# A change to a kernel

A Trainium2 kernel in raw Bass. Each change is traced through the code before it is run; then its result is given, and at the end why.

## The inputs

From the reference program:

~~~python
D_MODEL = 1024
BATCH = 1
SEQ = 512
DEPTH = 1
N_BRANCH = 4
D_MIX = D_MODEL // N_BRANCH
HEAD_A = 64
H_A = D_MIX // HEAD_A
LORA_W = 32
LORA_A = 32
LORA_V = 32
LORA_G = 64
LNX_EPS = 64e-5
CHUNK = 128
GROUP_B = 64
G_B = D_MIX // GROUP_B
CONV_K = 3
GROUP_D = 16
G_D = D_MIX // GROUP_D
N_STATE = 64
D_FF = 4 * D_MODEL
EPS = 1e-6
LN_EPS = 1e-5
A_COLS = 3 * D_MIX + LORA_W + LORA_A + LORA_G
B_COLS = 2 * D_MIX
C_COLS = 3 * D_MIX
D_COLS = D_MIX
GATE_COLS = N_BRANCH * D_MODEL
OFF_B = A_COLS
OFF_C = OFF_B + B_COLS
OFF_D = OFF_C + C_COLS
OFF_G = OFF_D + D_COLS
N_IN = OFF_G + GATE_COLS
DEPTH_2 = 2
HEAD_DIM = 64
N_HEADS_TOTAL = D_MODEL // HEAD_DIM
N_MEM_HEADS = 4
N_MIX_HEADS = N_HEADS_TOTAL - N_MEM_HEADS
D_MIX_2 = N_MIX_HEADS * HEAD_DIM
D_MEMQ = N_MEM_HEADS * HEAD_DIM
MEM_TOKENS = 256
D_FF_2 = 2816
CONV_WIDTH = 3
ROPE_THETA = 10000.0
Q_BLOCK = 128
DILATED_BRANCHES = ((128, 1), (512, 4), (2048, 16))
N_MIXERS = 2
N_A_LAYERS = (DEPTH_2 + 1) // 2
def setup_inputs(seed=0):
    out = dict(first_inputs(seed))
    for name, value in second_inputs(seed + 1).items():
        if name != "x":
            out[name + "_2"] = value
    return out
def setup_inputs(seed=0):
    import zlib
    import numpy as np
    out = dict(_drawn_inputs(seed))
    spreads = {}
    factors = {'rwkv_w2': 8.0,
     'rwkv_a0': 8.0,
     'rwkv_kk': 2.952,
     'rwkv_ka': 2.771,
     'rwkv_lnx_w': 5.404,
     'rwkv_lnx_b': 8.0,
     'sg_ln_w': 5.601,
     'sg_ln_b': 8.0,
     'sg_bs': 3.898,
     's5_a_re': 64.0,
     's5_a_im': 64.0,
     's5_b_re': 64.0,
     's5_b_im': 64.0,
     's5_c_re': 64.0,
     's5_c_im': 64.0,
     's5_log_dt': 64.0,
     'norm_mem_2': 4.68,
     'conv_b_2': 2.759}
    for name, (base, spread) in spreads.items():
        noise = np.random.default_rng([zlib.crc32(name.encode()), seed]).standard_normal(out[name].shape)
        drawn = base * np.exp(spread * noise) if base else spread * noise
        out[name] = __import__('jax').numpy.asarray(drawn.astype(out[name].dtype))
    for name, factor in factors.items():
        out[name] = (out[name] * factor).astype(out[name].dtype)
    return out
~~~

## The kernel

This version passes the check below. Parts that the changes do not touch are left out, as marked.

~~~python
from contextlib import ExitStack
import numpy as np
import concourse.bass as bass
from concourse import mybir
from concourse.alu_op_type import AluOpType as ALU
F32 = mybir.dt.float32
F32R = mybir.dt.float32r
ACT = mybir.ActivationFunctionType
AX = mybir.AxisListType
P = 128
T = 512
D = 1024
KT = D // P
DM = 256
H_A, HD = 4, 64
C = 32
NCK = T // C
NB = 4
FF_GROUPS = 4096 // D
FF2 = 2816 // P
FF2_GROUPS = [8, 8, 6]
NH, NMH = 12, 4
MT = 256
QB = T // P
S5T = 8
Q = 8
NQ = T // Q
SLOTS, BANKS, ADA = 4, 4, 4
N_FOX, N_DIL = 21, 20
N_KV = 4
EPS, LN_EPS, LNX_EPS = 1e-6, 1e-5, 64e-5
NEG = -1e30
PI = float(np.pi)
PI_IN = 3.1415925
TWO_PI = [6.28125, 0.0019350051879882812, 3.019916e-07]
ROUND = 1.5 * 2.0 ** 23
def mixer_pieces():
    order = [("conv_in", 6), ("sg_in", 4), ("s5_in", 2), ("rwkv_in", 7)]
    order += [("conv_gate", 4), ("conv_out", 1)] * 2
    order += [("sg_gate", 4), ("sg_out", 1), ("sg_gate", 4), ("s5_gate", 4), ("sg_out", 1)]
    order += [("s5_gate", 1), ("s5_out", 1)] * 4
    return order + [("rwkv_gate", 8), ("rwkv_out", 2)]
def vec_columns():
    sizes = [("c", 8), ("ada_b", 48), ("g_mix", 8), ("mu", 7), ("w0", 2), ("a0", 2), ("kk", 2), ("ka", 2), ("rk", 2),
             ("sg_w", 2), ("sg_b", 2), ("conv_w", 6), ("s5_d", 2), ("a_re", 8), ("a_im", 8), ("log_dt", 8),
             ("g_ffn", 8), ("g_final1", 8), ("g_mix2", 16), ("g_mem2", 16), ("g_ffn2", 16), ("b_f", 1),
             ("cw2", 2 * 3 * 44), ("cb2", 2 * 44), ("g_final", 8), ("lnx_w", 64), ("lnx_b", 64)]
    at, cols = 0, {}
    for name, n in sizes:
        cols[name] = (at, n)
        at += n
    return cols, at
VEC, NVEC = vec_columns()
def const_columns():
    sizes = [("ident", 128), ("ones", 128), ("hsum", 128), ("lt", 64), ("gt", 64), ("ge", 64),
             ("stack", 64), ("sum32", 32), ("hm", 2), ("rot", 128)]
    at, cols = 0, {}
    for name, n in sizes:
        cols[name] = (at, n)
        at += n
    return cols, at
CON, NCON = const_columns()
X_DONE = [8 + 8 * FF_GROUPS + 8, 8 + 8 * FF_GROUPS + 8 + 8 + 24]
NP, NMP = NH // 2, NMH // 2
UNITS = [(pair, b, (b + 1) * P, b * (b + 1) // 2 * P) for pair in range(NP) for b in range(QB)] + \
        [(NP + pair, b, MT, 0) for pair in range(NMP) for b in range(QB)]
P_SETS = 3
class Counts:
    def __init__(self):
        self.value = {}
    def next(self, name, by=1):
        self.value[name] = self.value.get(name, 0) + by
        return self.value[name]
def build(nc, A, out):
# ... lines 75 to 80 left out
    with ExitStack() as ctx:
        def sb(name, shape, dt=F32):
            return ctx.enter_context(nc.sbuf_tensor(name, shape, dt))
        sems = {}
        def S(name):
            if name not in sems:
                sems[name] = ctx.enter_context(nc.semaphore(name))
            return sems[name]
# ... lines 89 to 100 left out
        ARENA = 21504
# ... lines 102 to 106 left out
        banks8 = ctx.enter_context(nc.psum_tensor("ps", [P, 8, T], F32))
        ps = [banks8[:, i, :] for i in range(8)]
        PA, PB, PC, PD = ps[4:]
        a_dram = nc.dram_tensor("pair_scores", (H_A, C, NCK, C), F32, kind="Internal").ap()
        t_dram = nc.dram_tensor("pair_inverse", (2, H_A, NCK, C // 2, C), F32, kind="Internal").ap()
        kern_dram = nc.dram_tensor("s5_kernels", (2 * Q - 1, 16, 256), F32, kind="Internal").ap()
        u_dram = nc.dram_tensor("s5_u", (8, 16, 2, Q, NQ), F32, kind="Internal").ap()
        y_dram = nc.dram_tensor("s5_y", (Q, 16, 2, 8, NQ), F32, kind="Internal").ap()
        def V(name, i=0, n=None):
            at, size = VEC[name]
            return vec[:, at + i:at + i + (n or 1)]
        def K(name):
            at, size = CON[name]
            return con[:, at:at + size]
# ... lines 121 to 141 left out
        rw_in = place([("r", (2, T)), ("k", (2, T)), ("v", (2, T)), ("m", (T,)), ("lw", (2, T)), ("a", (2, T)),
                       ("kk", (2, T)), ("cum", (2, T)), ("e", (2, T))], at=base_at)
        rw_bd = place([("ab", (NCK, 64)), ("akT", (NCK, 64)), ("vt", (NCK, 64)), ("rbT", (NCK, 64)),
                       ("rkT", (NCK, 64)), ("tT", (NCK, 64)), ("kt", (NCK, P))], at=base_at)
        rw_sol = place([("as", (C, C)), ("z", (C // 2, C)), ("o", (NCK, 64))],
                       at=max(rw_in["end"], rw_bd["end"]))
# ... lines 148 to 152 left out
        sg_m = place([("z", (4, T)), ("mu", (T,)), ("sq", (2, T)), ("ws", (4, P)), ("bs", (2, P)), ("caus", (P,))],
                     at=base_at + 7 * T)
        sg_m["vt"] = sg_m["sq"].rearrange("p k (n c) -> p k n c", n=QB)
        assert sg_m["end"] <= sol_at
        s5_m = place([("e", (2, S5T, P)), ("toep", (16, Q, 16)), ("g", (2, S5T, P)), ("u_turned", (16, NQ)),
# ... lines 158 to 169 left out
        def gate_room(p):
            if p < 12:
                return work[:, 2 + p % 4, :] if p % 4 < 2 else sol_o[:, T * (p % 4 - 2):T * (p % 4 - 1)]
            if p < 16:
                return late_rooms[p - 12]
            if p < 20 or 24 <= p < 28:
                return arena[:, 2048 + p % 4 * T:2048 + p % 4 * T + T]
            if p < 24:
                return arena[:, sol_at + p % 4 * T:sol_at + p % 4 * T + T] if p < 23 else late_rooms[0]
            return arena[:, 4096 + p % 4 * T:4096 + p % 4 * T + T]
# ... lines 180 to 195 left out
        rw_bt = rw_pad["k"].rearrange("p a n h c -> p (a n h c)").rearrange("p (n c) -> p n c", n=NCK)
        state = work[:, 2, 0:6 * HD].rearrange("p (a b c) -> p a b c", a=3, b=2)
        chain_y = work[:, 3, 0:2 * HD].rearrange("p (a b) -> p a b", a=2)
        block = ctx.enter_context(nc.Block())
        lora = work[:, 5, 0:DM]
        masks = work[:, 0:3, :].rearrange("p a b -> p (a b)")[:, 0:(QB * (QB + 1) // 2) * P]
        def mn(pair, k):
            return pair[:, k // 2, MT * (k % 2):MT * (k % 2) + MT]
# ... lines 204 to 295 left out
            def load_high(q):
                if q >= SLOTS:
                    pool.wait_ge(S("w_used"), q - SLOTS + 1)
                pool.dma_start(w_hi[:, q % SLOTS, :], A["w"][q]).then_inc(S(f"high_in{q % SLOTS}"), 16)
            def load_low(q):
                pool.wait_ge(S(f"high_in{q % SLOTS}"), 16 * (q // SLOTS + 1))
                pool.tensor_scalar(w_lo[:, q % SLOTS, :], w_hi[:, q % SLOTS, :].bitcast(F32), -1.0, 0.0,
                                   ALU.mult, ALU.add).then_inc(S("negated"), 1)
                pool.wait_ge(S("negated"), q + 1)
                pool.dma_start(w_lo[:, q % SLOTS, :], A["w"][q], accum_op=ALU.add).then_inc(S(f"low_in{q % SLOTS}"), 16)
# ... lines 306 to 316 left out
        def _(dve):
            n = Counts()
            def do(ins, name="dve_step"):
                ins.then_inc(S(name), 1)
                dve.wait_ge(S(name), n.next(name))
            def need(name, by=1):
                dve.wait_ge(S(name), n.next(name, by))
            def both_parts(hi, lo, src, name):
                do(dve.tensor_copy(hi, src))
                do(dve.tensor_tensor(lo, src, hi.bitcast(F32), ALU.subtract), name)
            def add_square(k, sq, acc):
                need("square")
                if k == 0:
                    do(dve.tensor_copy(acc, sq(k)), "square_used")
                else:
                    do(dve.tensor_tensor(acc, acc, sq(k), ALU.add), "square_used")
            def add_square_x(k):
                add_square(k, lambda k: work[:, k % 2, :], work[:, 2, :])
            def last_terms(update, gain=None, after=add_square_x):
                def finish(k):
                    after(k)
                    if gain is not None:
                        need("h_high")
                        do(dve.scalar_tensor_tensor(h_lo[:, k, :], x[:, k, :], gain(k), h_hi[:, k, :].bitcast(F32),
                                                    ALU.mult, ALU.subtract), "h_ready")
                for k in range(KT):
                    update(k)
                    if k:
                        finish(k - 1)
                finish(KT - 1)
            def two_squares(k):
                for slot, acc in ((0, work[:, 2, :]), (1, work[:, 3, :])):
                    add_square(k, lambda _: work[:, slot, :], acc)
            def finish_rstd():
                need("rms_ready")
                do(dve.reciprocal(rstd, rstd))
            def norm_start():
                need("rms_ready")
                do(dve.reciprocal(work[:, 3, :], work[:, 3, :]))
            def norm(gain, shift):
                def low(k):
                    need("h_high")
                    do(dve.scalar_tensor_tensor(h_lo[:, k, :], work[:, 4 + k % 2, :], shift(k), h_hi[:, k, :].bitcast(F32),
                                                ALU.add, ALU.subtract), "h_ready")
                for k in range(KT):
                    do(dve.scalar_tensor_tensor(work[:, 4 + k % 2, :], x[:, k, :], gain(k), work[:, 3, :], ALU.mult, ALU.mult), "norm_scaled")
                    if k:
                        low(k - 1)
                low(KT - 1)
            def add_to_x(k, gate=None):
                need("tile")
                bank = ps[n.value["bank"] % BANKS]
                if gate is None:
                    do(dve.tensor_tensor(x[:, k, :], bank[:], x[:, k, :], ALU.add), "dve_freed")
                else:
                    do(dve.scalar_tensor_tensor(x[:, k, :], bank[:], gate, x[:, k, :], ALU.mult, ALU.add), "dve_freed")
                n.value["bank"] += 1
            n.value["bank"] = 0
            def tile():
                need("tile")
                n.value["bank"] += 1
                return ps[(n.value["bank"] - 1) % BANKS]
            def skip(tiles):
                n.next("tile", tiles)
                n.value["bank"] += tiles
            def modulate(group, a, b):
                for k in range(a, b):
                    q, acc = 8 * group + k, ada_m["sum"][:, group % 2, :]
                    dve.wait_ge(S(f"ada_in{q % ADA}"), 16 * (q // ADA + 1))
                    w = ada_m["ada"][:, q % ADA, :]
                    if k == 0:
                        do(dve.tensor_scalar(acc, w, c_act[:, k:k + 1], None, ALU.mult), "ada_used")
                    else:
                        do(dve.scalar_tensor_tensor(acc, w, c_act[:, k:k + 1], acc, ALU.mult, ALU.add), "ada_used")
                if b == 8:
                    do(dve.memset(small[:, 39, :], 0.0), "ada_sum")
            def modulation(group, groups=1):
                if group < 3:
                    dve.wait_ge(S("ada_taken"), 8 * (group + groups))
                else:
                    need("ada_total", groups)
                cols = slice(8 * group, 8 * (group + groups))
                do(dve.tensor_tensor(mod[:, cols], PA[:, cols], V("ada_b", 8 * group, 8 * groups), ALU.add))
            def shifted(i):
                v = rw_in
                dst = [v["r"][:, 0], v["r"][:, 1], v["k"][:, 0], v["k"][:, 1], v["v"][:, 0], v["v"][:, 1], v["m"]][i]
                bank = tile()
                do(dve.tensor_scalar(dst, bank[:], keep[:, i:i + 1], None, ALU.mult))
                do(dve.scalar_tensor_tensor(dst[:, 1:], bank[:, :T - 1], V("mu", i), dst[:, 1:], ALU.mult, ALU.add), "dve_freed")
            def vector_recurrence():
                v, bd, sol = rw_in, rw_bd, rw_sol
                e, cum, lw, kk = v["e"], v["cum"], v["lw"], v["kk"]
                reset = e[:, 1, :]
# ... lines 410 to 446 left out
                half = lambda ap, g: ap[64 * g:64 * g + 64].rearrange("p (n t) -> p n t", t=C)
                pad = lambda name, k, g: rw_pad[name][64 * g:64 * g + 64, k, :, g, :]
                pc = small[:, 25:29, :].rearrange("p a b -> p (a b)").rearrange("p (k n) -> p k n", k=2)
                for k in range(2):
                    need("rw_exp")
                    for g in range(2):
                        do(dve.tensor_tensor(pad("r", k, g), half(v["r"][:, k], g), half(e[:, 0], g), ALU.mult))
                    do(dve.tensor_copy(pc[:, k, :], e[:, 0].rearrange("p (n t) -> p n t", t=C)[:, :, C - 1]))
                    do(dve.tensor_tensor(lw[:, k], cum[:, k], lw[:, k], ALU.subtract), "rw_before")
                    need("rw_exp")
                    for g in range(2):
                        do(dve.scalar_tensor_tensor(pad("a", k, g), half(kk[:, k], g), -1.0, half(e[:, 1], g), ALU.mult, ALU.mult))
                    need("rw_exp")
                    for g in range(2):
                        do(dve.tensor_tensor(pad("b", k, g), half(v["a"][:, k], g), half(e[:, 0], g), ALU.mult))
                        do(dve.tensor_tensor(pad("k", k, g), half(v["k"][:, k], g), half(e[:, 0], g), ALU.mult), "rw_padded")
                def bd_copy(dst, mask=None, per=8, name=None):
                    for q in range(NCK // per):
                        need("bd")
                        i = n.value["bd"] - 1
                        src = ps[4 + i % 4][:, 0:per * (T // per)].rearrange("p (n c) -> p n c", n=per)
                        d = dst[:, per * q:per * q + per, :]
                        if mask is None:
                            ins = dve.tensor_copy(d, src)
                        else:
                            ins = dve.tensor_tensor(d, src, mask.unsqueeze(1).broadcast_to((P, per, 64)), ALU.mult)
                        do(ins, "bd_used")
                bd_copy(bd["ab"], K("lt"))
                do(dve.memset(small[:, 39, :], 0.0), "ab_scores")
                bd_copy(bd["akT"], K("gt"))
                bd_copy(bd["rkT"], K("ge"))
                bd_copy(bd["rbT"], K("ge"))
                do(dve.memset(bd["tT"], 0.0), "tT_clear")
                bd_copy(bd["kt"], per=4)
                for k in range(2):
                    for g in range(2):
                        do(dve.tensor_copy(pad("k", k, g), half(v["v"][:, k], g)), "v_padded")
                bd_copy(bd["vt"])
                bd_copy(rw_bt, per=4)
                skip(4)
# ... lines 487 to 495 left out
                def beside():
                    skip(8)
                    for f in range(4):
                        yield from gate_steps(4 + f)
                    for f in range(KT):
                        if f % 2 == 0:
                            skip(1)
                        yield from gate_steps(f, glu_tiles=True)
                steps, turn = beside(), [0]
                def step_beside():
                    u = turn[0]
                    turn[0] += 1
                    if u not in (0, 10, 16, 18, 24, 26, 32, 34):
                        next(steps, None)
                do(dve.memset(state, 0.0), "state_set")
                for c in range(NCK):
                    now, then = c % 2, 1 - c % 2
                    for p in range(2):
                        do(dve.tensor_scalar(state[:, 2, p, :], state[:, now, p, :], pc[:, p, c:c + 1], None, ALU.mult))
                    need("rec_y", 2)
                    do(dve.tensor_copy(chain_y[0:64, 0, :], ps[4][0:64, 0:HD]), "rec_y_copied")
                    step_beside()
                    need("rec_sa", 2)
                    do(dve.tensor_copy(chain_y[0:64, 1, :], ps[6][0:64, 0:HD]), "rec_sa_copied")
                    step_beside()
                    for p in range(2):
                        need("rec_state")
                        if p == 0 and c:
                            need("rec_o")
                        do(dve.scalar_tensor_tensor(state[:, then, p, :], ps[4 + p][:, P:P + HD], pc[:, p, c:c + 1], state[:, 2, p, :],
                                                    ALU.mult, ALU.add), "state_set")
                    step_beside()
                for _ in steps:
                    pass
                need("rec_o")
                need("rec_o_copied", 2 * NCK)
                o, sq = sol["o"], bd["ab"]
                mean, var = small[:, 29:31, :].rearrange("p a b -> p (a b)"), small[:, 31:33, :].rearrange("p a b -> p (a b)")
                spread = lambda s: s.unsqueeze(2).broadcast_to((P, NCK, HD))
# ... lines 535 to 556 left out
            def vector_layer(layer):
# ... lines 558 to 573 left out
                def memory_norm(i):
                    if i < KT:
                        add_square(i, mem_sq, mem_total)
                    elif i == 9:
                        need("rms_ready")
                        do(dve.reciprocal(mem_rstd, mem_rstd))
                    elif i > 9:
                        for k in range(4 * (i - 10), 4 * (i - 10) + 4):
                            do(dve.scalar_tensor_tensor(mem_t(k), mem_in[:, k, :], V("g_mem2", 8 * layer + k), mem_rstd,
                                                        ALU.mult, ALU.mult))
                            both_parts(mn(g_hi, k), mn(g_lo, k), mem_t(k), "mem_ready")
# ... lines 585 to 600 left out
                def take(i):
                    need("v_turned")
                    do(dve.tensor_copy(at_m["v"][:, :, P * i:P * i + P], ps[6 + i % 2][:].rearrange("p (a b) -> p a b", a=QB)), "v_taken")
# ... lines 604 to 637 left out
                def pair_low(pair):
                    need("head_hi")
                    do(dve.tensor_tensor(g_lo[:, pair, :], ps[6 + pair % 2][:], g_hi[:, pair, :].bitcast(F32), ALU.subtract), "heads")
                for s in range(len(UNITS) + 1):
                    if s < len(UNITS):
# ... lines 643 to 645 left out
                        if pair < NP and layer == 1:
# ... lines 647 to 650 left out
                            src = pr
                        do(dve.tensor_reduce(top, src, AX.X, ALU.max, negate=True), "score_top")
                    if s:
                        u = s - 1
# ... lines 655 to 725 left out
            def turn_square(re, im):
                do(dve.tensor_tensor(t1, re, re, ALU.mult))
                do(dve.tensor_tensor(t2, im, im, ALU.mult))
                do(dve.tensor_tensor(t3, re, im, ALU.mult))
                do(dve.tensor_tensor(re, t1, t2, ALU.subtract))
                do(dve.tensor_scalar(im, t3, 2.0, None, ALU.mult))
            def complex_product(dst, a, b, tmp):
                do(dve.tensor_tensor(dst[0], a[0], b[0], ALU.mult))
                do(dve.tensor_tensor(tmp, a[1], b[1], ALU.mult))
                do(dve.tensor_tensor(dst[0], dst[0], tmp, ALU.subtract))
                do(dve.tensor_tensor(dst[1], a[0], b[1], ALU.mult))
                do(dve.tensor_tensor(tmp, a[1], b[0], ALU.mult))
                do(dve.tensor_tensor(dst[1], dst[1], tmp, ALU.add))
# ... lines 739 to 801 left out
            L = 1
# ... lines 803 to 835 left out
            count = [0]
            def gate_steps(f, glu_tiles=False):
                first = count[0] < 8
                bank = tile()
# ... lines 840 to 851 left out
            def gated(f):
                for _ in gate_steps(f):
                    pass
# ... lines 855 to 874 left out
            def s5_sums():
                need("s5_y_in", 32 * Q)
                for k in range(2):
                    do(dve.scalar_tensor_tensor(m["sum"][:, k, :], m["u"][:, k].rearrange("p j n -> p (j n)"), V("s5_d", k), m["y"][:, k, :],
                                                ALU.mult, ALU.add), "s5_sum")
            def s5_split():
                for k in range(2):
                    need("s5_gelu")
                    in_order = lambda v: v[:, 4 + k, :].rearrange("p (n j) -> p j n", j=Q)
                    both_parts(in_order(g_hi), in_order(g_lo), m["gelu"][:, k, :].rearrange("p (j n) -> p j n", j=Q), "s5_y")
# ... lines 885 to 890 left out
            def mixer_update(k):
                do(dve.scalar_tensor_tensor(x[:, k, :], tile()[:], mod[:, 16 + k:17 + k], x[:, k, :], ALU.mult, ALU.add), "x_done")
                modulate(3 + k // 4, 2 * (k % 4), 2 * (k % 4) + 2)
# ... lines 894 to 927 left out
        def _(act):
            n = Counts()
            n.value["bank"] = 0
            def do(ins, name="act_step"):
                ins.then_inc(S(name), 1)
                act.wait_ge(S(name), n.next(name))
            def need(name, by=1):
                act.wait_ge(S(name), n.next(name, by))
            def tile():
                need("tile")
                n.value["bank"] += 1
                return ps[(n.value["bank"] - 1) % BANKS]
            def skip(tiles):
                n.next("tile", tiles)
                n.value["bank"] += tiles
            def rms(tiles, src, sq, bank, dst, width, ready=None):
                for k in range(tiles):
                    if ready is not None:
                        act.wait_ge(S("x_done"), ready + k + 1)
                    done = n.value.get("square", 0)
                    if done >= 2:
                        act.wait_ge(S("square_used"), done - 1)
                    do(act.activation(sq(k), src(k), ACT.Square), "square")
                need("squares_total")
                do(act.activation(dst, bank[:, 0:width], ACT.Sqrt, bias=small[:, 38, 0:1], scale=1.0 / D), "rms_ready")
            def high_shifted(shift):
                for k in range(KT):
                    need("norm_scaled")
                    do(act.activation(h_hi[:, k, :], work[:, 4 + k % 2, :], ACT.Identity, bias=shift(k)), "h_high")
            def rms_x(ready=None):
                rms(KT, lambda k: x[:, k, :], lambda k: work[:, k % 2, :], PB, work[:, 3, :], T, ready)
            def square(src, dst, gain=1.0):
                done = n.value.get("square", 0)
                if done >= 2:
                    act.wait_ge(S("square_used"), done - 1)
                do(act.activation(dst, src, ACT.Square, scale=gain), "square")
            def root(bank, dst, width=T):
                need("squares_total")
                do(act.activation(dst, bank[:, 0:width], ACT.Sqrt, bias=small[:, 38, 0:1], scale=1.0 / D), "rms_ready")
            def high_and_squares(ready, gain, first=None):
                for k in range(KT):
                    act.wait_ge(S("x_done"), ready + k + 1)
                    if first is None:
                        square(x[:, k, :], work[:, k % 2, :])
                    else:
                        square(x[:, k, :], work[:, 0, :])
                        square(x[:, k, :], work[:, 1, :], first(k))
                    do(act.activation(h_hi[:, k, :], x[:, k, :], ACT.Identity, scale=gain(k)), "h_high")
                root(PB, rstd)
            def values(i, width, layer):
                bank = tile()
                act.wait_ge(S("v_turned"), 8 * layer + i - 1)
                do(act.activation(rope_t[:, i % 2, 0:width], bank[:, 0:width], ACT.Copy), "v_copied")
# ... lines 981 to 1013 left out
            for k in range(2):
                need("sg_turned")
                do(act.activation(m["vt"][:, k].rearrange("p n c -> p (n c)"), ps[6 + k][:], ACT.Copy), "sg_vt")
            m = s5_m
            need("s5_outputs", 2)
# ... lines 1019 to 1022 left out
            def gate():
# ... lines 1024 to 1026 left out
                elif 12 <= p < 16:
                    act.wait_ge(S("bd"), 18)
                    act.wait_ge(S("gated"), 12)
                elif 16 <= p < 20:
                    act.wait_ge(S("bd"), 18)
                elif 20 <= p < 23:
                    act.wait_ge(S("scratch_out"), 80 + 16 * H_A)
# ... lines 1034 to 1039 left out
            def glu_gate():
                skip(1)
                bank = tile()
                if count[1]:
                    act.wait_ge(S("glu_used"), count[1])
                do(act.activation(glu, bank[:], ACT.Sigmoid), "glu_gate")
                count[1] += 1
            def clear(i):
                do(act.activation(rw_pad["all"][:, 2048 * i:2048 * i + 2048], K("ident")[:, 0:1].broadcast_to((P, 2048)), ACT.Copy, scale=0.0),
                   "rw_cleared")
# ... lines 1050 to 1093 left out
            def outputs(c):
                need("rec_o")
                for p in range(2):
                    rows = slice(64 * p, 64 * p + 64)
                    at = P + HD
                    do(act.activation(rw_sol["o"][rows, c, :], ps[6 + p][rows, at:at + HD], ACT.Copy), "rec_o_copied")
            def beside():
                skip(4)
                for f in range(4):
                    gate()
                    yield
                    for _ in range(2):
                        glu_gate()
                        yield
                for f in range(4):
                    gate()
                    yield
            steps, turn = beside(), [0]
            def step_beside():
                turn[0] += 1
                if turn[0] - 1 in (8, 10, 12, 16, 18, 20, 24, 26, 28, 32, 34, 36, 40, 44):
                    next(steps)
            for c in range(NCK):
                need("rec_y", 2)
                do(act.activation(chain_y[64:128, 0, :], ps[5][64:128, 0:HD], ACT.Copy), "rec_y_copied1")
                step_beside()
                need("rec_sa", 2)
                do(act.activation(chain_y[64:128, 1, :], ps[7][64:128, 0:HD], ACT.Copy), "rec_sa_copied1")
                step_beside()
                outputs(c)
# ... lines 1124 to 1178 left out
                def pair_high(pair):
                    need("head_out")
                    do(act.activation(g_hi[:, pair, :], ps[6 + pair % 2][:], ACT.Copy), "head_hi")
# ... lines 1182 to 1223 left out
        def _(pe):
# ... lines 1225 to 1228 left out
            def need(name, by=1):
                pe.wait_ge(S(name), n.next(name, by))
            def open_piece():
                slot = piece[0] % SLOTS
                pe.wait_ge(S(f"low_in{slot}"), 16 * (piece[0] // SLOTS + 1))
                piece[0] += 1
                return slot
            def product_steps(slot, blocks, hi, lo, owner, width=T, first_block=0, ready=None, first=True):
                if len(freed) >= BANKS:
                    pe.wait_ge(S(freed[-BANKS][0]), freed[-BANKS][1])
# ... lines 1239 to 1253 left out
            def product(*args, **options):
                for _ in product_steps(*args, **options):
                    pass
            of = lambda pair: (lambda k: pair[:, k, :])
            h = (of(h_hi), of(h_lo))
            def project(tiles, owner, operand=h, width=T, blocks=8, ready=None):
                for i in range(tiles):
                    slot = open_piece()
                    product(slot, blocks, *operand, owner if isinstance(owner, str) else owner[i], width,
                            ready=ready if i == 0 else None)
            def h_tile(k):
                need("h_ready")
            def modulation(group):
                pe.wait_ge(S("ada_sum"), group - 2)
                for k in range(8):
                    mm = pe.matmul(PA[:, 8 * group + k:8 * group + k + 1], ada_m["sum"][:, group % 2, P * k:P * k + P], K("ones")[:, 0:1],
                                   start=True, stop=True)
                mm.then_inc(S("ada_total"), 1)
            def modulation_piece(q, slots):
                pe.wait_ge(S(f"ada_in{q % ADA}"), 16 * (q // ADA + 1))
                for k in range(8):
                    col = q // 8 * 8 + k
                    mm = pe.matmul(PA[:, col:col + 1], slots[:, q % ADA, P * k:P * k + P], small[:, 0, q % 8:q % 8 + 1],
                                   start=(q % 8 == 0 and k == 0), stop=(q % 8 == 7 and k == 7), skip_group_check=True)
                mm.then_inc(S("ada_taken"), 1)
            def total_squares(acc, width=T, count=KT, bank=PB):
                squares[0] += count
                pe.wait_ge(S("square_used"), squares[0])
                pe.matmul(bank[:, 0:width], K("ones"), acc, start=True, stop=True).then_inc(S("squares_total"), 1)
            def swap(i):
                pe.wait_ge(S("rope_copied"), i + 1)
                if i >= 2:
                    pe.wait_ge(S("rope_done"), i - 1)
                pe.matmul(ps[6 + i % 2][:], K("rot"), rope_t[:, i % 2, :], start=True, stop=True).then_inc(S("rope_swapped"), 1)
            def turn_values(i, width, layer):
                if i < 6:
                    pe.wait_ge(S("v_scaled"), 6 * layer + i + 1)
                else:
                    pe.wait_ge(S("v_copied"), 2 * layer + i - 5)
                if i >= 2:
                    pe.wait_ge(S("v_taken"), 8 * layer + i - 1)
                elif layer:
                    pe.wait_ge(S("rope_done"), 12)
                for b in range(width // P):
                    mm = pe.transpose(ps[6 + i % 2][:, P * b:P * b + P], rope_t[:, i % 2, P * b:P * b + P], K("ident"))
                mm.then_inc(S("v_turned"), 1)
            def attention(layer):
# ... lines 1301 to 1305 left out
                def scores(u):
# ... lines 1307 to 1312 left out
                    for g in range(2):
                        keys = at_m["k"][half(g), pair, 0:width] if pair < NP else at_m["km"][half(g), pair - NP, :]
                        mm = pe.matmul(bank(g)[:, 0:width], at_m["q"][half(g), pair, P * qb:P * qb + P], keys,
                                       start=True, stop=not fox)
                    if fox:
                        for g in range(2):
                            pe.matmul(bank(g)[:, 0:width], parts_r[half(g), :], h_lo[half(g), pair, 0:width], start=False, stop=False)
                        for g in range(2):
                            mm = pe.matmul(bank(g)[:, P * qb:P * qb + P], eye_r[:], causal_r[:], start=False, stop=True)
                    mm.then_inc(S("scores"), 1)
                def pair_output(pair):
# ... lines 1324 to 1385 left out
            project(1, "dve_freed")
            for k in range(2):
                need("sg_normed")
                for b in range(QB):
                    mm = pe.transpose(ps[6 + k][:, P * b:P * b + P], m["z"][:, 2 + k, P * b:P * b + P], K("ident"))
                mm.then_inc(S("sg_turned"), 1)
            project(1, "dve_freed")
            need("sg_w_masked")
            for k in range(2):
                need("sg_vt")
                for g in range(2):
                    for b in range(QB):
                        mm = pe.matmul(ps[4 + k][64 * g:64 * g + 64, P * b:P * b + P], m["vt"][:, k, b, 64 * g:64 * g + 64],
                                       m["ws"][:, 2 * k + g, :], start=True, stop=True)
                mm.then_inc(S("sg_mixed"), 1)
            project(1, "dve_freed")
            m = s5_m
            pe.wait_ge(S("s5_u_in"), 32 * Q)
            pe.wait_ge(S("sg_y"), 2)
            for s in range(S5T):
                for part in range(2):
                    for g in range(2):
                        mm = pe.matmul(ps[4 + part][halves[g], NQ * s:NQ * s + NQ], m["e"][:, part, s, halves[g]], m["u_turned"][:, 2 * s + g, :],
                                       start=True, stop=True)
            mm.then_inc(S("s5_inputs"), 2)
            project(2, "dve_freed")
            pe.wait_ge(S("s5_toep"), 1)
            need("s5_states")
            for s in range(S5T):
                for g in range(2):
                    cols = slice(NQ * s, NQ * s + NQ)
                    pe.matmul(ps[6 + g][:, cols], m["toep"][:, 2 * s + g].rearrange("p j c -> p (j c)"), m["u_turned"][:, 2 * s + g, :],
                              start=True, stop=False)
                    for part in range(2):
                        mm = pe.matmul(ps[6 + g][:, NQ * s + 1:NQ * s + NQ], m["g"][halves[g], part, s, :],
                                       m["w"][halves[g], part, NQ * s:NQ * s + NQ - 1], start=False, stop=(part == 1))
            mm.then_inc(S("s5_outputs"), 2)
            project(2, "dve_freed")
            def branch_out(b, tiles):
                y = (lambda k: g_hi[:, 2 * b + k, :], lambda k: g_lo[:, 2 * b + k, :])
                for q in range(tiles // 4):
                    slot = open_piece()
                    for i in range(4):
                        product(slot, 2, *y, "gated", first_block=2 * i, first=(i == 0))
            v, bd = rw_in, rw_bd
            project(2, "gate")
            pe.wait_ge(S("lora_in"), 16)
            pe.wait_ge(S("rw_m"), 2)
            pe.wait_ge(S("s5_out"), 2)
            def adapted(rows, first_bank, after=None):
                for k in range(2):
                    if after is not None:
                        pe.wait_ge(S(after), k + 1)
                    pe.matmul(ps[first_bank + k][:], lora[rows, P * k:P * k + P], v["m"][rows, :],
                              start=True, stop=True).then_inc(S("rw_adapted"), 1)
            adapted(slice(0, 32), 4)
            adapted(slice(32, 64), 6)
            project(2, "gate")
            adapted(slice(64, 128), 4, "rw_decay")
            pe.wait_ge(S("conv_y"), 2)
            branch_out(0, 4)
            for k in range(2):
                need("rw_kk_square")
                pe.wait_ge(S("rw_g"), k + 1)
                pe.matmul(ps[4 + k][:], K("hsum"), v["e"][:, k], start=True, stop=True).then_inc(S("rw_head_sum"), 1)
            project(4, "gate")
            for k in range(2):
                need("rw_rk")
                pe.wait_ge(S("rw_a"), k + 1)
                pe.matmul(ps[6 + k][:], K("hsum"), v["e"][:, k], start=True, stop=True).then_inc(S("rw_head_sum"), 1)
            branch_out(0, 4)
            pe.wait_ge(S("rw_padded"), 4)
            banks = [0]
            def blocks(lhs, rhs, width, per):
                for q in range(NCK // per):
                    i = banks[0]
                    if i >= 4:
                        pe.wait_ge(S("bd_used"), i - 3)
                    banks[0] += 1
                    for c in range(per):
                        for p in range(2):
                            mm = pe.matmul(ps[4 + i % 4][64 * p:64 * p + 64, width * c:width * c + width], lhs(p, per * q + c),
                                           rhs(p, per * q + c), start=True, stop=True)
                    mm.then_inc(S("bd"), 1)
            pad = lambda name: (lambda p, c: rw_pad[name][:, p, c].rearrange("a h t -> a (h t)"))
            blocks(pad("a"), pad("b"), 64, 8)
            project(1, "gate")
            blocks(pad("k"), pad("a"), 64, 8)
            project(1, "gate")
            blocks(pad("k"), pad("r"), 64, 8)
            project(1, "gate")
            blocks(pad("b"), pad("r"), 64, 8)
            project(1, "gate")
            blocks(pad("k"), lambda p, c: K("ident"), P, 4)
            pe.wait_ge(S("v_padded"), 4)
            blocks(pad("k"), lambda p, c: K("stack"), 64, 8)
            blocks(pad("b"), lambda p, c: K("ident"), P, 4)
            branch_out(1, 4)
            project(4, "gate")
            project(4, "gate")
            def beside():
                y = lambda b: (lambda k: g_hi[:, 2 * b + k, :], lambda k: g_lo[:, 2 * b + k, :])
                slot = open_piece()
                for i in range(4):
                    yield from product_steps(slot, 2, *y(1), "gated", first_block=2 * i, first=(i == 0))
                for _ in range(4):
                    yield from product_steps(open_piece(), 8, *h, "gate")
                    slot = open_piece()
                    for i in range(4):
                        yield from product_steps(slot, 2, *y(2), "glu_gate" if i % 2 else "gated", first_block=2 * i, first=(i == 0))
                for _ in range(4):
                    yield from product_steps(open_piece(), 8, *h, "gate")
            steps = beside()
            pe.wait_ge(S("tT_in"), 16 * 8)
            pe.wait_ge(S("bd_used"), 18)
            pe.wait_ge(S("s5_y"), 2)
            rows = halves
            at_s, at_o = slice(P, P + HD), slice(P + HD, P + 2 * HD)
            for c in range(NCK):
                now = c % 2
                for p in range(2):
                    need("state_set", 1 if c or p == 0 else 0)
                    pe.matmul(ps[4 + p][rows[p], 0:HD], bd["akT"][rows[p], c, :], bd["vt"][rows[p], c, :], start=True, stop=False)
                    pe.matmul(ps[4 + p][rows[p], 0:HD], pad("a")(p, c), state[:, now, p, :], start=False, stop=True).then_inc(S("rec_y"), 1)
                next(steps, None)
                if c:
                    need("rec_o_copied", 2)
                for p in range(2):
                    need("rec_y_copied1" if p else "rec_y_copied")
                    pe.matmul(ps[6 + p][rows[p], 0:HD], bd["tT"][rows[p], c, :], chain_y[rows[p], 0, :],
                              start=True, stop=True).then_inc(S("rec_sa"), 1)
                next(steps, None)
                for p in range(2):
                    pe.matmul(ps[4 + p][:, at_s], bd["kt"][rows[p], c, :], bd["vt"][rows[p], c, :], start=True, stop=False)
                    need("rec_sa_copied1" if p else "rec_sa_copied")
                    pe.matmul(ps[4 + p][:, at_s], rw_bt[rows[p], c, :], chain_y[rows[p], 1, :], start=False, stop=True).then_inc(S("rec_state"), 1)
                for p in range(2):
                    pe.matmul(ps[6 + p][rows[p], at_o], pad("r")(p, c), state[:, now, p, :], start=True, stop=False)
                    pe.matmul(ps[6 + p][rows[p], at_o], bd["rbT"][rows[p], c, :], chain_y[rows[p], 1, :], start=False, stop=False)
                    mm = pe.matmul(ps[6 + p][rows[p], at_o], bd["rkT"][rows[p], c, :], bd["vt"][rows[p], c, :], start=False, stop=True)
                mm.then_inc(S("rec_o"), 1)
                next(steps, None)
            for _ in steps:
                pass
            project(4, "gate")
            pe.wait_ge(S("o_padded"), 2)
            opad = rw_pad["a"].rearrange("p a n h c -> p (a n h c)").rearrange("p (n x) -> p n x", n=NCK)
            for p in range(2):
                rows = slice(64 * p, 64 * p + 64)
                for c in range(NCK):
                    mm = pe.matmul(ps[4 + p][:, C * c:C * c + C], opad[rows, c, :], K("sum32")[rows, :], start=True, stop=True)
                mm.then_inc(S("rw_o"), 1)
            pe.wait_ge(S("rw_out"), 2)
            branch_out(3, 8)
            for q in range(16, 24):
                modulation_piece(q, ada_m["ada"])
            project(7, "x_done", ready=lambda k: need("merged"))
            modulation(3)
            project(1, "x_done")
            modulation(4)
            g = (of(g_hi), of(g_lo))
            hidden = lambda k: need("hidden")
            total_squares(work[:, 2, :])
            for group in range(FF_GROUPS):
                project(8, "hidden_relu", ready=h_tile if group == 0 else None)
                project(2, "x_done", operand=g, ready=hidden)
                if group == 0:
                    modulation(5)
                project(6, "x_done", operand=g)
            n.next("x_done", 8)
            for layer in range(2):
                if layer == 0:
                    project(1, "dve_freed", ready=h_tile)
                    total_squares(work[:, 2, :], count=2 * KT)
                    total_squares(work[:, 3, :], count=0, bank=PA)
                    project(9, "dve_freed")
                    total_squares(mem_total, MT)
                    project(2, "dve_freed")
                else:
                    for i in range(12):
                        project(1, "rope_copied", ready=h_tile if i == 0 else None)
                        if i == 0:
                            total_squares(work[:, 2, :])
                        else:
                            swap(i - 1)
                        if i == 9:
                            total_squares(mem_total, MT)
                    swap(11)
                for i in range(6):
                    project(1, "v_scaled")
                    if i:
                        turn_values(i - 1, T, layer)
                turn_values(5, T, layer)
                project(3 if layer == 0 else 2, "dve_freed")
                mem = (lambda k: mn(g_hi, k), lambda k: mn(g_lo, k))
                project(2, "dve_freed", operand=mem, width=MT, ready=lambda k: need("mem_ready"))
                for i in range(2):
                    project(1, "v_copied", operand=mem, width=MT)
                    if i:
                        turn_values(6, MT, layer)
                turn_values(7, MT, layer)
                attention(layer)
                pe.wait_ge(S("heads"), (NP + NMP) * (layer + 1))
                project(8, "x_done", operand=g)
                for group, pairs in enumerate(FF2_GROUPS):
                    if group == 0:
                        project(1, "conv_scaled", ready=h_tile)
                        total_squares(work[:, 2, :])
                    project(2 * pairs - (group == 0), "conv_scaled")
                    project(8, "x_done", operand=g, blocks=pairs, ready=hidden)
            total_squares(work[:, 2, :])
def pieces_of(w):
    k = w.shape[0] // P
    out = np.zeros((w.shape[1] // P, P, D), w.dtype)
    out[:, :, :k * P] = w.reshape(k, P, -1, P).transpose(2, 1, 0, 3).reshape(-1, P, k * P)
    return out
def small_pieces_of(w):
    return w.reshape(2, P, -1, 4, P).transpose(2, 1, 3, 0, 4).reshape(-1, P, D)
def columns(v):
    return v.reshape(-1, P).T
def constants():
    i, j = np.arange(P)[:, None], np.arange(64)[None, :]
    same = (i // C % 2) == (j // C)
    rot = np.zeros((P, P))
    for k in range(P):
        if k % HD < HD // 2:
            rot[k, k + HD // 2] = 1
        else:
            rot[k, k - HD // 2] = -1
    con = {"ident": np.eye(P), "ones": np.ones((P, P)), "hsum": np.kron(np.eye(2), np.ones((HD, HD))),
           "lt": same & (j % C < i % C), "gt": same & (j % C > i % C), "ge": same & (j % C >= i % C),
           "stack": (i % HD) == j, "sum32": (i % C) == np.arange(C)[None, :], "hm": (i // C % 2) == np.arange(2)[None, :],
           "rot": rot}
    con = np.concatenate([con[name] for name in CON], axis=1).astype(np.float32)
    c = np.arange(C // 2)[None, :, None] + (C // 2) * (np.arange(P)[:, None, None] // 64)
    eye = (c == np.arange(C)[None, None, :]).reshape(P, -1).astype(np.float32)
    q, k = np.arange(T)[:, None], np.arange(T)[None, :]
    fox = np.where(k <= q, 0.0, NEG)
    d = q - k
    count = ((d >= 0) & (d <= P)).astype(int) + ((d >= 0) & (d % 4 == 0)) + ((d >= 0) & (d % 16 == 0))
    dil = np.where(count > 0, np.log(np.maximum(count, 1)), NEG)
    by_block = lambda m: np.concatenate([m[b * P:b * P + P, 0:(b + 1) * P] for b in range(QB)], axis=1).astype(np.float32)
    inv = (np.float32(1.0) / np.float32(10000.0) ** (np.arange(0, HD, 2, dtype=np.float32) / np.float32(HD))).astype(np.float32)
    ang = np.arange(T, dtype=np.float32)[:, None] * inv[None, :]
    rope = np.stack([np.tile(np.cos(ang).T, (4, 1)), np.tile(np.sin(ang).T, (4, 1))], axis=1).astype(np.float32)
    caus = (np.arange(P)[:, None] <= np.arange(P)[None, :]).astype(np.float32)
    part_rows = np.zeros((P, P), np.float32)
    for g in range(2):
        part_rows[64 * g:64 * g + 3] = 1
    return dict(con=con, eye=eye, part_rows=part_rows, mask_fox=np.ascontiguousarray(fox[:P, :P].astype(np.float32)), mask_dil=by_block(dil), rope=rope, caus=caus, s5_zeros=np.zeros(((Q - 1) * 16, 256), np.float32))
def layout(i):
    i = {k: np.asarray(v) for k, v in i.items()}
    first = {k: v[0] for k, v in i.items() if not k.endswith("_2") and v.ndim > 1 and v.shape[0] == 1}
    w_in = first["w_in"]
    a_cols = 3 * DM + 128
    off_c, off_d, off_g = a_cols + 2 * DM, a_cols + 5 * DM, a_cols + 6 * DM
    glu = first["s5_glu_w"].reshape(DM, 2, KT, P).transpose(0, 2, 1, 3).reshape(DM, 2 * D)
    gates = pieces_of(w_in[:, off_g:])
    sources = {"conv_in": pieces_of(w_in[:, off_c:off_d]), "sg_in": pieces_of(w_in[:, a_cols:off_c]),
               "s5_in": pieces_of(w_in[:, off_d:off_g]), "rwkv_in": pieces_of(w_in[:, :a_cols]),
# ... lines 1646 to 1691 left out
def kernel(**inputs):
    import concourse.bacc as bacc
    from concourse.bass_utils import run_bass_kernel_spmd
    nc = bacc.Bacc("TRN2", target_bir_lowering=False, num_devices=1, dynamic_dma_scratch_size=4096)
    arrays = layout(inputs)
    aps = {k: nc.dram_tensor(f"in_{k}", v.shape, mybir.dt.from_np(v.dtype), kind="ExternalInput").ap() for k, v in arrays.items()}
    out = nc.dram_tensor("out_y", (P, KT, T), F32, kind="ExternalOutput").ap()
    build(nc, aps, out)
    r = run_bass_kernel_spmd(nc, [{f"in_{k}": v for k, v in arrays.items()}], core_ids=[0])
    y = r.results[0]["out_y"]
    return np.ascontiguousarray(y.transpose(2, 1, 0)).reshape(1, T, D)
~~~

## The check

Each version is built for the chip and then run in the instruction-level simulator with its race detector on. The run must end, and the outputs must be finite and agree with the reference within bounds. A version can fail by a data race, a semaphore race, a deadlock, NaN or inf, wrong values, a read of memory that it has not written, or a refusal by the build. The simulator fills memory that was never written with NaN and refuses most reads of bytes that still belong to an earlier tile.

## Change 1, to the kernel above

~~~diff
--- before.py
+++ after.py
@@ -1503,9 +1503,10 @@
             at_s, at_o = slice(P, P + HD), slice(P + HD, P + 2 * HD)
             for c in range(NCK):
                 now = c % 2
+                need("state_set", 2 if c else 1)
                 for p in range(2):
-                    need("state_set", 1 if c or p == 0 else 0)
                     pe.matmul(ps[4 + p][rows[p], 0:HD], bd["akT"][rows[p], c, :], bd["vt"][rows[p], c, :], start=True, stop=False)
+                for p in range(2):
                     pe.matmul(ps[4 + p][rows[p], 0:HD], pad("a")(p, c), state[:, now, p, :], start=False, stop=True).then_inc(S("rec_y"), 1)
                 next(steps, None)
                 if c:
@@ -1517,12 +1518,15 @@
                 next(steps, None)
                 for p in range(2):
                     pe.matmul(ps[4 + p][:, at_s], bd["kt"][rows[p], c, :], bd["vt"][rows[p], c, :], start=True, stop=False)
+                for p in range(2):
                     need("rec_sa_copied1" if p else "rec_sa_copied")
                     pe.matmul(ps[4 + p][:, at_s], rw_bt[rows[p], c, :], chain_y[rows[p], 1, :], start=False, stop=True).then_inc(S("rec_state"), 1)
                 for p in range(2):
-                    pe.matmul(ps[6 + p][rows[p], at_o], pad("r")(p, c), state[:, now, p, :], start=True, stop=False)
-                    pe.matmul(ps[6 + p][rows[p], at_o], bd["rbT"][rows[p], c, :], chain_y[rows[p], 1, :], start=False, stop=False)
-                    mm = pe.matmul(ps[6 + p][rows[p], at_o], bd["rkT"][rows[p], c, :], bd["vt"][rows[p], c, :], start=False, stop=True)
+                    pe.matmul(ps[6 + p][rows[p], at_o], bd["rbT"][rows[p], c, :], chain_y[rows[p], 1, :], start=True, stop=False)
+                for p in range(2):
+                    pe.matmul(ps[6 + p][rows[p], at_o], bd["rkT"][rows[p], c, :], bd["vt"][rows[p], c, :], start=False, stop=False)
+                for p in range(2):
+                    mm = pe.matmul(ps[6 + p][rows[p], at_o], pad("r")(p, c), state[:, now, p, :], start=False, stop=True)
                 mm.then_inc(S("rec_o"), 1)
                 next(steps, None)
             for _ in steps:
~~~

### Trace

1. Hunks, all in the TensorE recurrence loop `for c in range(NCK)` (16 trips).
- Hunk 1: the per-`p` wait on `state_set` becomes one `need("state_set", 2 if c else 1)` before both `p`; the y group is split into two `p` loops. Touches `ps[4+p][rows[p], 0:64]`, `state`, `rec_y`.
- Hunk 2a: the state group is split into two `p` loops. Touches `ps[4+p][:, 128:192]`, `rec_sa_copied`, `rec_sa_copied1`, `rec_state`.
- Hunk 2b: the output group becomes three `p` loops, ordered rbT (start), rkT, r (stop). Touches `ps[6+p][rows[p], 192:256]`, `chain_y[:, 1]`, `state`, `rec_o`.

2. `state_set` counts. VectorE increments once at `do(dve.memset(state, 0.0), "state_set")`, then twice per trip: after trip c the value is 1+2(c+1). Old waits: c=0 waits 1, 1; c=1 waits 2, 3; c=15 waits 30, 31. New waits: c=0 waits 1, c=1 waits 3, c=8 waits 17, c=15 waits 31. The final total is unchanged at 31, and each wait is at least the old one. Value 3 means both `state[:, then, p]` writes and both VectorE reads of banks 4 and 5 from trip 0 are done.

3. Can the earlier wait deadlock? Value 1+2c needs VectorE's p=1 update of trip c-1. That needs `rec_state` = 2c and, for c-1>0, `rec_o` = c-1, both incremented by TensorE instructions issued before the wait. VectorE's `step_beside()` calls ahead of that update already stood ahead of the p=0 update, which the old code awaited at the same point. The third `step_beside()` comes after both updates. No TensorE instruction lies between the old first wait and the new one, so no new cycle forms.

4. Interleaved accumulation groups. The Trainium skill, "PSUM — Partial Sum Buffer", states that a first matmul clears written-bits over only its own bank and quadrants. p=0 and p=1 use banks 4 and 5, or 6 and 7. Per bank the sequence stays start, accumulate, stop: bank 4 sees akT (start), a (stop), kt (start, all 128 partitions), bt (stop). In bank 6 the new first matmul, rbT, carries `start=True`, rkT has neither flag, and r carries the stop. All three write `[rows[p], at_o]`, so the sum is the same up to fp32 rounding order. No `next(steps, None)` falls inside a group.

5. Hunk 2a moves kt(p=1), a write to bank 5, ahead of `need("rec_sa_copied")`. Does it collide with ScalarE's read `ps[5][64:128, 0:HD]`? That read increments `rec_y_copied1`, and TensorE ran `need("rec_y_copied1" if p else "rec_y_copied")` for both p earlier in the trip: value c+1 (1 at c=0, 16 at c=15). VectorE's read of `ps[5][:, P:P+HD]` in trip c-1 is covered by `state_set` = 1+2c. Its read in this trip waits on `rec_state` = 2c+2, incremented by bt(p=1). Bank 5 therefore has no reader at that moment. The operands `bd["kt"]` and `bd["vt"]` are covered by `bd_used` ≥ 18 before the loop.

6. `rec_state` order: bt(0) gives 2c+1, bt(1) gives 2c+2, as before. VectorE reads bank 4 at 2c+1 while TensorE writes banks 5, 6 and 7, which are different banks.

7. Hunk 2b, readers of banks 6 and 7. rbT(0) follows both `rec_sa_copied` and `rec_sa_copied1` = c+1, so the copies out of `ps[6][0:64, 0:HD]` and `ps[7][64:128, 0:HD]` are finished and `chain_y[:, 1]` is written. The previous `outputs(c-1)` reads are covered by `need("rec_o_copied", 2)`. `mm` is now r(p=1), the last matmul issued. The Trainium skill, "TensorE: Matmul & The Clock Gate", states that matmuls start and end in program order, so `rec_o` = c+1 covers all six.

8. Reads of `state[:, now]` now come last. VectorE overwrites that slot in trip c+1 (its `then`), after `need("rec_o")` at p=0, value c+1. The increment sits on the r(p=1) read itself, and r(p=0) precedes it. `chain_y[:, 1]` is rewritten after `rec_sa` = 2c+4, raised by later matmuls.

9. Row tiles. Newly adjacent matmuls from rows 0:64 and 64:128 may overlap, and the PSUM page forbids that only within one bank. akT(0)/akT(1), kt(0)/kt(1), rbT and rkT pairs each write separate banks. Bank 6 sees rows 0:64 twice, then the 128-row r(0); bank 7 sees rows 64:128 twice, then r(1). No two disjoint row tiles share a bank. `product_steps` is partly left out; its calls keep their positions.

10. Weighing. Counts match, the `state_set` waits only strengthen, each bank keeps a legal flag sequence, and operands and slices are unchanged. The riskiest new access is kt(p=1) writing bank 5 before the sa waits, closed by `need("rec_y_copied1" if p else "rec_y_copied")` and the hoisted `state_set` wait. The version should pass.

Verdict before the run: it passes the check (chance of passing: 93 in 100).

### Result

The version passed the check. It also gave the right result on a Trainium2 chip.

## Why change 1 passed

A near version failed with a data race:

~~~text
PsumBankConflict: PSUM bank conflict (core 0): DVE READ(ps) and the earlier PE WRITE(ps) both use PSUM bank 4, partitions 0-31, and nothing orders them: the earlier instruction is PE instruction #1562 and engine DVE is only synchronized with PE instructions through #1548.
Prior Instruction I-11004 :  PE Matmult out=[dt.float32@ps_set+2048:[[4096, 64], [1, 64]]] in=[dt.float32@arena_set+12352:[[21504, 64], [1, 64]], dt.float32@arena_set+11328:[[21504, 64], [1, 64]]] start_tensor_calc=True stop_tensor_calc=False tile_size=(64, 64) tile_position=(0, 0) 
[cut]
~~~

From that version to this one:

~~~diff
--- before.py
+++ after.py
@@ -1504,8 +1504,8 @@
             for c in range(NCK):
                 now = c % 2
+                need("state_set", 2 if c else 1)
                 for p in range(2):
                     pe.matmul(ps[4 + p][rows[p], 0:HD], bd["akT"][rows[p], c, :], bd["vt"][rows[p], c, :], start=True, stop=False)
                 for p in range(2):
-                    need("state_set", 1 if c or p == 0 else 0)
                     pe.matmul(ps[4 + p][rows[p], 0:HD], pad("a")(p, c), state[:, now, p, :], start=False, stop=True).then_inc(S("rec_y"), 1)
                 next(steps, None)
~~~

The fragile place is the akT matmul that opens each trip's y group in `ps[4 + p][rows[p], 0:HD]`. VectorE's state update of the previous trip reads `ps[4 + p][:, P:P + HD]`, other columns of the same bank. The Trainium skill, "PSUM — Partial Sum Buffer", states the deciding rule: two engines on one bank and quadrant collide even at different addresses. `need("state_set", 2 if c else 1)` holds both akT writes until `state_set` is 1+2c, when both reads are finished.

The near version waited only ahead of the matmul that reads `state`, leaving akT unguarded. Its message names I-11004: `ps_set+2048` (4 × 512, so bank 4, column 0), 64 partitions by 64 columns, start set, stop clear, which matches akT for p=0. The VectorE read is cut from the message. The printed loop leaves one candidate. The copy of `ps[4][0:64, 0:HD]` is ordered against akT by `rec_y` and `rec_y_copied`, so the read is the previous trip's update from `ps[4]`, which waits only on `rec_state` (and, after trip 0, `rec_o`) values raised before that akT. In the original kernel the per-`p` wait stood before each akT and protected it. Harm from the near version on a chip: not run.

The trace in hindsight. Step 2 decided it: the waits 1, 3, 17, 31 recount correctly, and it tied value 3 to VectorE's finished reads of banks 4 and 5. It did not name the akT write as the access those reads threaten. Step 10 ranked kt(p=1) riskiest, while the near run failed at an akT write to bank 4. Step 3 rested on `step_beside()`, whose `gate_steps` is partly left out. Step 9 rested on `product_steps`, also partly left out. The completed run with the race detector on settles both doubts for the check.

To carry over. When a loop of accumulation groups is split or reordered, check that the first matmul into each PSUM bank, not only the one consuming the awaited SBUF data, stays behind the wait covering another engine's read of that bank, even a read of other columns.
